# A change to a kernel

A Trainium2 kernel in raw Bass for eight cores. Each change is traced through the code before it is run; then its result is given, and at the end why.

## The inputs

From the reference program:

~~~python
D_MODEL = 1024
BATCH = 8
SEQ = 2048
DEPTH = 2
DEC_BATCH = 128
DEC_SEQ = 8
PAST_LEN = 16384
PAGE_SIZE = 128
GLA_HEADS = 4
GLA_KEY_DIM = D_MODEL // 2
GLA_VAL_DIM = D_MODEL
GLA_HEAD_K = GLA_KEY_DIM // GLA_HEADS
GLA_HEAD_V = GLA_VAL_DIM // GLA_HEADS
GLA_GATE_RANK = 16
GLA_GATE_NORMALIZER = 16.0
GLA_CHUNK = 64
POOL_WIDTH = D_MODEL // 2
POOL_WINDOWS = (2, 4, 8, 16)
POOL_GROUPS = 4
POOL_GROUP_DIM = POOL_WIDTH // POOL_GROUPS
POOL_HIST = 15
SG_WIDTH = D_MODEL // 2
SG_GROUPS = 4
SG_GROUP_DIM = SG_WIDTH // SG_GROUPS
SG_CHUNK = 128
N_BRANCHES = 3
D_FF = 4 * D_MODEL
EPS = 1e-6
SPLIT_SIZES = (GLA_KEY_DIM, GLA_KEY_DIM, GLA_VAL_DIM, GLA_VAL_DIM, GLA_GATE_RANK,
               POOL_WIDTH, SG_WIDTH, SG_WIDTH, N_BRANCHES * D_MODEL)
IN_COLS = 2 * GLA_KEY_DIM + 2 * GLA_VAL_DIM + GLA_GATE_RANK + POOL_WIDTH + 2 * SG_WIDTH + N_BRANCHES * D_MODEL
kernel_name = "hybrid_gla_pool_sgmlp_decode_step"
def setup_inputs(seed: int = 0) -> dict:
    key = jax.random.key(seed)
    ks = jax.random.split(key, 24)
    f32 = jnp.float32
    def nrm(k, shape, scale):
        return jax.random.normal(k, shape, f32) * scale
    return {
        "x_prompt": nrm(ks[0], (BATCH, SEQ, D_MODEL), 1.0),
        "x_sample": nrm(ks[1], (DEC_BATCH, DEC_SEQ, D_MODEL), 1.0),
        "state_gla": nrm(ks[2], (DEPTH, DEC_BATCH, GLA_HEADS, GLA_HEAD_K, GLA_HEAD_V), 1.0),
        "state_pool": nrm(ks[3], (DEPTH, DEC_BATCH, POOL_HIST, POOL_WIDTH), 1.0),
        "norm_mix": 1.0 + nrm(ks[4], (DEPTH, D_MODEL), 0.02),
        "w_in": nrm(ks[5], (DEPTH, D_MODEL, IN_COLS), D_MODEL ** -0.5),
        "w_gk2": nrm(ks[6], (DEPTH, GLA_GATE_RANK, GLA_KEY_DIM), GLA_GATE_RANK ** -0.5),
        "b_gk": nrm(ks[7], (DEPTH, GLA_KEY_DIM), 0.01),
        "gla_norm": 1.0 + nrm(ks[8], (DEPTH, GLA_HEAD_V), 0.02),
        "w_pool_mix": nrm(ks[9], (DEPTH, POOL_GROUPS, POOL_GROUP_DIM, POOL_GROUP_DIM), POOL_GROUP_DIM ** -0.5),
        "pool_scale": 1.0 + nrm(ks[10], (DEPTH, POOL_WIDTH), 0.02),
        "w_spatial": nrm(ks[11], (DEPTH, SG_GROUPS, SG_CHUNK, SG_CHUNK), SG_CHUNK ** -0.5),
        "b_spatial": 1.0 + nrm(ks[12], (DEPTH, SG_GROUPS, SG_CHUNK), 0.02),
        "w_br_a": nrm(ks[13], (DEPTH, GLA_VAL_DIM, D_MODEL), GLA_VAL_DIM ** -0.5),
        "w_br_b": nrm(ks[14], (DEPTH, POOL_WIDTH, D_MODEL), POOL_WIDTH ** -0.5),
        "w_br_c": nrm(ks[15], (DEPTH, SG_WIDTH, D_MODEL), SG_WIDTH ** -0.5),
        "w_out": nrm(ks[16], (DEPTH, D_MODEL, D_MODEL), D_MODEL ** -0.5),
        "norm_ffn": 1.0 + nrm(ks[17], (DEPTH, D_MODEL), 0.02),
        "w_ff1": nrm(ks[18], (DEPTH, D_MODEL, D_FF), D_MODEL ** -0.5),
        "w_ff2": nrm(ks[19], (DEPTH, D_FF, D_MODEL), D_FF ** -0.5),
        "norm_final": 1.0 + nrm(ks[20], (D_MODEL,), 0.02),
    }
~~~

## The kernel

This version passes the check below. Parts that the changes do not touch are left out, as marked.

~~~python
import numpy as np
import concourse.bass as bass
import concourse.mybir as mybir
from concourse.bass_utils import run_bass_kernel_spmd
F32 = mybir.dt.float32
BF16 = mybir.dt.bfloat16
AF = mybir.ActivationFunctionType
ALU = mybir.AluOpType
NCORES = 8
D = 1024
KT = 8
SEQ = 2048
DEPTH = 2
NSEQ_S = 16
LS = 8
# ... lines 16 to 18 left out
NSLOT = 7
WINDOWS = (2, 4, 8, 16)
NTILE = 17
NB = 4
T = 512
S = "S"
QSCALE = 128.0 ** -0.5
V_GLAN, V_BGK, V_PSC = 0, 4, 12
# ... lines 27 to 40 left out
def gla_main(l, b):
# ... lines 42 to 46 left out
    g = [("go", l, b, m) for m in range(8)]
    if b == 0:
        return [("vS", l, 0), v[0], v[1], ("glrS", l), ("glr", l, b), v[2], ("gateS", l), gate[0], v[3], ("gatexS", l), gx[0], gate[1], ("vS", l, 1), v[4], gx[1],
                v[5], v[6], v[7], ("kS", l), k[0], ("qS", l), q[0], gate[2], k[1], gx[2], q[1], gate[3], k[2], gx[3], q[2], k[3], q[3],
                ("goS", l, 0), g[0], g[1], g[2], ("sp1", l), g[3], ("goS", l, 1), g[4], ("sp2", l), g[5], ("prep", l), g[6], ("sp3", l, 0), g[7]]
# ... lines 52 to 68 stand in the diff
        if hp:
            out.append([("sp3", l, 1)])
# ... lines 71 to 98 stand in the diff
    out, n, left = [], 0, list(extra)
    for st in main:
        out.append(st)
        if st[0] in HEAVY:
            if n >= start and (n - start) % every == 0 and left:
                out += left.pop(0)
            n += 1
    for piece in left:
# ... lines 107 to 119 stand in the diff
        if l == 0:
# ... lines 121 to 137 stand in the diff
                if b == S:
                    for pi in range(3):
                        out += [("gtS", l, hf, pi), ("brS", l, hf, pi)]
                    continue
                for pi in range(3):
                    for m4 in range(4):
                        out += [("gt", l, hf, b, pi, m4), ("br", l, hf, b, pi, m4)]
                        if n == 0 and pi == 0:
# ... lines 146 to 156 stand in the diff
            if n < len(ffn):
                s, b = ffn[n]
                if b == S:
                    out += [("upS", l, s, 0), ("upS", l, s, 1)]
                else:
                    for m in range(KT):
                        out.append(("up", l, s, b, m))
                        if back and m in (2, 5):
                            out.append(back.pop(0))
            if n > 0:
                s, b = ffn[n - 1]
                for t in tiles(b):
                    out += [("dn", l, s, t, 0), ("dn", l, s, t, 1)]
# ... lines 170 to 181 stand in the diff
        self.eng = eng
        self.past = {}
    def wait_ge(self, sem, value):
        if value > self.past.get(id(sem), 0):
            self.eng.wait_ge(sem, value)
            self.past[id(sem)] = value
def build(counted):
    nc = bass.Bass("TRN2", target_bir_lowering=False)
    TT = timetable()
    def din(name, shape, dt=F32):
        return nc.dram_tensor(name, list(shape), dt, kind="ExternalInput").ap()
    def dout(name, shape):
        return nc.dram_tensor(name, list(shape), F32, kind="ExternalOutput").ap()
    def dtmp(name, shape, dt):
        return nc.dram_tensor(name, list(shape), dt, kind="Internal").ap()
# ... lines 197 to 213 left out
    vecs = din("vecs", [128, 20])
# ... lines 215 to 243 left out
    def sig(name, *key, by=1):
        total[name] = total.get(name, 0) + by
        value[(name,) + key] = total[name]
        return sem_of(name), by
    def at(name, *key):
        return sem_of(name), (0 if counted is None else counted["value"][(name,) + key])
# ... lines 250 to 253 left out
    def full(key):
        k, n = where(key)
        return sem_of("full%d" % k), n + 1
    def free(key):
        k, n = where(key)
        bank_frees[k] += 1
        return sem_of("free%d" % k), 1
    def freed(key):
        k, n = where(key)
        return sem_of("free%d" % k), n + 1
    def sbc(name, shape, dt=F32):
        return nc.alloc_sbuf_tensor(name, list(shape), dt)
    ps = nc.alloc_psum_tensor("ps", [128, 8, 512], F32)
    def bank(key):
        return ps[:, where(key)[0], :]
    vec_t = sbc("vec_t", [128, 20])
# ... lines 270 to 289 left out
    ssq = [sbc("ssq%d" % i, [128, 1]) for i in range(8)]
    wn = sbc("wn", [128, D])
# ... lines 292 to 294 left out
    W = RW + NSLOT * 8 * KB
    END = nc.sbuf_usable_end // 32 * 32
    assert W + 101 * KB <= END, (W + 101 * KB, END)
    def sba(name, shape, dt, kb):
        return nc.alloc_sbuf_tensor_at(name, list(shape), dt, offset=W + int(kb * KB))
    hnS = nc.alloc_sbuf_tensor_at("hnS", [128, KT, 128], BF16, offset=X0)
# ... lines 301 to 306 stand in the diff
        if t == 0:
            return hnS[:, :, :]
# ... lines 309 to 314 left out
    go = [sba("go%d" % p, [128, KT, T], BF16, (53, 16)[p]) for p in range(2)]
# ... lines 316 to 320 left out
    Sb = [sba("Sb%d" % h, [128, 256], BF16, 65 + 0.5 * h) for h in range(4)]
    sqg = [sba("sqg%d" % i, [128, 2, 128], BF16, 67 + i) for i in range(2)]
    tmp4 = [sba("tmp4_%d" % i, [128, 4, 128], F32, 69 + 2 * i) for i in range(2)]
    rsg = [sba("rsg%d" % i, [128, 256], F32, 73 + i) for i in range(2)]
# ... lines 325 to 334 left out
    goS = sba("goS", [128, KT, 128], BF16, 94)
# ... lines 336 to 338 left out
    sqgS = sba("sqgS", [128, 2, 128], BF16, 67.5)
    rsgS = sba("rsgS", [128, 256], F32, 85)
# ... lines 341 to 343 left out
    OBC = [sba("OBC%d" % i, [128, KT, T], BF16, (37, 0)[i]) for i in range(2)]
    vtk = sba("vtk", [128, 4, 512], BF16, 45)
    hst = sba("hst", [128, 2, 512], F32, 49)
    xfS = sba("xfS", [128, 4, NSEQ_S, 23], F32, 53)
# ... lines 348 to 351 left out
    OBS = sba("OBS", [128, KT, 128], BF16, 98)
# ... lines 353 to 355 left out
    sg = [sba("sg%d" % i, [128, T], F32, 85 + 2 * i) for i in range(2)]
# ... lines 357 to 361 left out
    hx = [sba("hx%d" % i, [128, D], BF16, (58, 24)[i]) for i in range(2)]
# ... lines 363 to 398 left out
    def pe_program():
# ... lines 400 to 420 left out
        def normed(stage, l, b):
# ... lines 422 to 435 left out
        def token_major(key, banks, w, rows_, kts=KT):
# ... lines 437 to 443 left out
        for st in TT:
# ... lines 445 to 456 left out
            elif kind == "T":
# ... lines 458 to 461 left out
                rows_ = {"i": xn, "o": hx, "f": fx}[stage][t % 2]
# ... lines 463 to 568 left out
            elif kind == "sp3":
                _, l, hp = st
# ... lines 571 to 580 left out
            elif kind == "smp":
                _, l, u = st
                hp, i = u // NSEQ_S, u % NSEQ_S
# ... lines 584 to 599 left out
            elif kind == "sN":
                _, l, hp = st
# ... lines 602 to 732 left out
    def act_program():
        act = Seq(nc.scalar)
# ... lines 735 to 747 stand in the diff
                _, stage, l, t = st
                s = ssq[t % 8]
                if stage == "i":
                    act.wait_ge(*at("x%d" % (t % NX), t))
                    src, junk = xt[t % NX], xj
                    if t == 7:
                        act.wait_ge(*at("tab", 0))
                elif stage == "o":
                    for hf in range(2):
                        act.wait_ge(*freed(("out", l, t, hf)))
                    src, junk = hB[t], hx[t % 2]
# ... lines 759 to 853 left out
            elif kind == "go":
# ... lines 855 to 860 left out
                A(out=go[b % 2][:, m, :], in_=bank(st), func=AF.Silu).then_inc(*free(st))
            elif kind == "goS":
# ... lines 863 to 866 left out
                act.wait_ge(*full(st))
# ... lines 868 to 880 stand in the diff
                    continue
                act.wait_ge(*freed(("kv", l, t, h2)))
                act.wait_ge(*full(("o", l, t, h2)))
                for i in range(2):
# ... lines 885 to 887 left out
                    A(out=Sb[h][:, :], in_=U[h][:, :], func=AF.Copy, scale=eblP[h][:, t + 1:t + 2]).then_inc(*sig("Sb", l, t, h))
            elif kind in ("N", "sN"):
# ... lines 890 to 902 stand in the diff
                A(out=r[:, :], in_=r[:, :], func=AF.Exp, scale=-0.5).then_inc(*sig("rsg", l, t, h2))
            elif kind == "smp":
# ... lines 905 to 916 stand in the diff
                    act.wait_ge(*at("U", l, 15, h))
                    A(out=U[h][:, :], in_=U[h][:, :], func=AF.Copy, scale=eblP[h][:, 16:17]).then_inc(*sig("ufin", l, h))
# ... lines 919 to 930 stand in the diff
                _, l, b, g = st
                if b == 0:
                    for h in range(4):
                        act.wait_ge(*freed(("q", l, NB - 1, h)))
                        act.wait_ge(*freed(("k", l, NB - 1, h)))
                        act.wait_ge(*at("ebl", l, NB - 1, h))
                else:
                    act.wait_ge(*at("pool", l, b - 1, 3, "end"))
# ... lines 939 to 1013 left out
            elif kind == "fin":
                t = st[1]
                s = ssq[t % 8]
                if t < NTILE - 1:
                    for hf in range(2):
                        act.wait_ge(*freed(("dn", 1, 3, t, hf)))
                    if t >= 8:
                        act.wait_ge(*at("final", t - 8))
                    else:
                        act.wait_ge(*at("normed", "o", 1, NTILE - 1))
                    if t == 0:
                        act.wait_ge(*full(("T", "o", 1, NTILE - 1)))
                    A(out=fj[:, :], in_=hB[t][:, :], func=AF.Square, accum_out=s[:, 0:1]).then_inc(*sig("sumsq", "y", t))
                    act.wait_ge(*at("sumsq", "y", t))
                    A(out=s[:, 0:1], in_=s[:, 0:1], func=AF.Ln, bias=EPS, scale=1.0 / D).then_inc(*sig("lnms", "y", t))
                    act.wait_ge(*at("lnms", "y", t))
# ... lines 1030 to 1036 stand in the diff
                    A(out=fj[:, 512:1024], in_=hB[t][:, 512:1024], func=AF.Square, accum_out=s1[:, 0:1]).then_inc(*sig("sumsq", "y1", t))
                    act.wait_ge(*at("sumsq", "y1", t))
                    act.wait_ge(*at("half", t))
                    A(out=s1[:, 0:1], in_=s1[:, 0:1], func=AF.Ln, bias=s0[:, 0:1], scale=1.0 / D).then_inc(*sig("lnms", "y", t))
                    act.wait_ge(*at("lnms", "y", t))
                    A(out=s1[:, 0:1], in_=s1[:, 0:1], func=AF.Exp, scale=-0.5).then_inc(*sig("rstd", "y", t))
    def dve_program():
        dve = Seq(nc.vector)
        V = nc.vector
# ... lines 1046 to 1050 left out
        def pool_adds(ev, l, key, src, g, nseq, L, dst):
            cur, lo = src, 0
            before = None
            if sums:
                dve.wait_ge(*at(*sums[-1]))
            sums.append((ev, l) + key + ("end",))
            for k, d in enumerate((1, 2, 4, 8)[:g + 1]):
                nx = pt[k % 2][:, 0:nseq * (15 + L)].rearrange("p (i t) -> p i t", i=nseq)
                n_ = 15 + L - lo - d
                if before is not None:
                    dve.wait_ge(*at(ev, l, *key, before))
                V.tensor_tensor(out=nx[:, :, lo + d:15 + L], in0=cur[:, :, lo + d:15 + L], in1=cur[:, :, lo:lo + n_], op=ALU.add).then_inc(*sig(ev, l, *key, k))
                before = k
                cur = nx
# ... lines 1065 to 1070 stand in the diff
        V.tensor_copy(out=ident_bf[:, :], in_=ident[:, :]).then_inc(*sig("identbf", 0))
        V.memset(wglr[:, :, :], 0.0).then_inc(*sig("zero", 0))
# ... lines 1073 to 1078 left out
        dve.wait_ge(*at("rst", 0))
        V.memset(rst[:, 0, 0:512:LS], 0.0).then_inc(*sig("rst", 1))
# ... lines 1081 to 1087 stand in the diff
                    for i in range(2):
                        dve.wait_ge(*freed(("wn0", i)))
                    if t == 2:
                        dve.wait_ge(*at("vecs", 0))
                        V.tensor_scalar(out=nbg[:, :], in0=vec_t[:, V_BGK:V_BGK + 8], scalar1=-1.0, scalar2=None, op0=ALU.mult).then_inc(*sig("nbg", 0))
                elif stage == "o":
                    src, dst = hB[t], hx[t % 2]
                    dve.wait_ge(*at("wn", 2 * l + 1))
                else:
                    src, dst = hB[t], fx[t % 2]
                    dve.wait_ge(*at("wn", 2 * l + 2))
# ... lines 1099 to 1103 left out
                V.scalar_tensor_tensor(out=dst[:, :], in0=src[:, :], scalar=ssq[t % 8][:, 0:1], in1=wn[:, :], op0=ALU.mult, op1=ALU.mult).then_inc(*sig("normed", stage, l, t))
# ... lines 1105 to 1157 left out
            elif kind == "A":
# ... lines 1159 to 1168 left out
                V.tensor_tensor(out=attT[t % 2][:, :, :], in0=bank(("att", l, t)).rearrange("p (h t) -> p h t", h=4),
# ... lines 1170 to 1175 stand in the diff
                    h = 2 * h2 + i
                    if t:
                        dve.wait_ge(*at("Sb", l, t - 1, h))
# ... lines 1179 to 1183 left out
                    z = V.scalar_tensor_tensor(out=U[h][:, :], in0=U[h][:, :], scalar=eblP[h][:, t:t + 1], in1=bank(key)[:, i * 256:(i + 1) * 256],
                                               op0=ALU.mult, op1=ALU.add)
                    if i == 0:
                        z.then_inc(*sig("U", l, t, h))
# ... lines 1188 to 1210 stand in the diff
                dve.wait_ge(*freed(("kS", l)))
                for h in range(4):
                    V.tensor_tensor(out=kd[:, h, :].rearrange("p (i t) -> p i t", t=LS), in0=kqS[:, 1, h, :].rearrange("p (i t) -> p i t", t=LS),
                                    in1=eblS[:, h, :].unsqueeze(2).broadcast_to([128, NSEQ_S, LS]), op=ALU.mult).then_inc(*sig("kd", l, h))
# ... lines 1215 to 1222 left out
            elif kind == "sp3":
                _, l, hp = st
# ... lines 1225 to 1228 left out
            elif kind == "smp":
                _, l, u = st
                hp, i = u // NSEQ_S, u % NSEQ_S
                if u + 1 < 2 * NSEQ_S:
# ... lines 1233 to 1235 left out
                    hp_ = n // NSEQ_S
                    V.tensor_scalar(out=km[n % 2][:, :], in0=ktokS[:, hp_ * 256:(hp_ + 1) * 256], scalar1=mcol[:, n % NSEQ_S:n % NSEQ_S + 1],
                                    scalar2=None, op0=ALU.mult).then_inc(*sig("km", l, n))
                key = ("kvS", l, u)
                dve.wait_ge(*full(key))
                for q in range(2):
                    z = V.scalar_tensor_tensor(out=Sf[u % NSF][:, q, :], in0=Sf[u % NSF][:, q, :], scalar=eblS[:, 2 * hp + q, i:i + 1],
# ... lines 1243 to 1251 stand in the diff
                dve.wait_ge(*at("vecs", 0))
                for g in range(4):
                    V.tensor_scalar(out=wpm[:, g, :], in0=wpm[:, g, :], scalar1=vec_t[:, V_PSC + l * 4 + g:V_PSC + l * 4 + g + 1], scalar2=None,
                                    op0=ALU.mult).then_inc(*sig("wpmS", l, g))
                dve.wait_ge(*at("cm", 0))
                dve.wait_ge(*at("wsT", l))
                V.tensor_tensor(out=wsT[:, :, :], in0=wsT[:, :, :], in1=cm[:, 0, :].unsqueeze(1).broadcast_to([128, 4, 128]), op=ALU.mult).then_inc(*sig("wsTm", l))
                dve.wait_ge(*at("rep", l))
                for g in range(4):
                    V.tensor_tensor(out=wsS[:, g, :].rearrange("p (i t) -> p i t", t=LS), in0=cm[:, 1, :].rearrange("p (i t) -> p i t", t=LS),
# ... lines 1262 to 1281 left out
            elif kind == "pl":
# ... lines 1283 to 1289 left out
                src = xf[:, g, :].unsqueeze(1)
                dst = OBC[b % 2][:, g, :].unsqueeze(1)
                cur, z = pool_adds("pool", l, (b, g), src, g, 1, T, dst)
                z.then_inc(*sig("pool", l, b, g, "end"))
                if b == 0:
                    dve.wait_ge(*at("invc", 0))
                    V.tensor_tensor(out=fix[:, :], in0=cur[:, 0, 15:31], in1=invc[:, g, :], op=ALU.mult).then_inc(*sig("fix", l, g))
# ... lines 1297 to 1310 stand in the diff
                dve.wait_ge(*freed(("uS", l)))
                V.tensor_tensor(out=OBS[:, 4:8, :], in0=bank(st).rearrange("p (g t) -> p g t", g=4), in1=OBS[:, 4:8, :], op=ALU.mult).then_inc(*free(st))
            elif kind == "sg":
# ... lines 1314 to 1318 left out
                V.tensor_tensor(out=uv, in0=bank(st).rearrange("p (g t) -> p g t", g=4), in1=uv, op=ALU.mult).then_inc(*free(st))
# ... lines 1320 to 1366 left out
            elif kind in ("up", "upS"):
# ... lines 1368 to 1379 left out
                else:
# ... lines 1381 to 1386 left out
                    rv = r[:, :].rearrange("p (m t) -> p m t", m=4)
                    V.tensor_tensor(out=aS[:, 4 * i:4 * i + 4, :], in0=rv, in1=rv, op=ALU.mult).then_inc(*sig("aS", l, s, i))
            elif kind == "dn":
# ... lines 1390 to 1393 left out
                if s == 0:
                    dve.wait_ge(*at("normed", "o", l, t))
                dve.wait_ge(*full(st))
                V.tensor_tensor(out=o, in0=o, in1=bank(st), op=ALU.add).then_inc(*free(st))
# ... lines 1398 to 1404 stand in the diff
                if t < NTILE - 1:
                    V.scalar_tensor_tensor(out=hB[t][:, :], in0=hB[t][:, :], scalar=ssq[t % 8][:, 0:1], in1=wn[:, :], op0=ALU.mult, op1=ALU.mult).then_inc(*sig("final", t))
                else:
                    for i in range(2):
                        c = slice(512 * i, 512 * i + 512)
                        V.scalar_tensor_tensor(out=hB[t][:, c], in0=hB[t][:, c], scalar=ssq[1][:, 0:1], in1=wn[:, c], op0=ALU.mult, op1=ALU.mult).then_inc(*sig("finalh", i))
# ... lines 1411 to 1416 stand in the diff
            pos = 0
            for src, kts in chunk_parts(l, nm):
                dst = ring[:, k, pos:pos + kts * 512].rearrange("p (k w) -> p k w", w=512)
                pos += kts * 512
                G.dma_start(out=dst, in_=src).then_inc(*sig("w%d" % k, c, by=16))
        after = {}
# ... lines 1423 to 1433 stand in the diff
            if kind == "layer":
                l = st[1]
                for h in range(4):
# ... lines 1437 to 1439 left out
                    G.memset(U[h][:, :], 0.0).then_inc(*sig("U0", l, h))
                if l:
                    pool.wait_ge(*full(("glr", l - 1, NB - 1)))
                    G.dma_start(out=wglr[:, :, 0:16], in_=w_glr[l]).then_inc(*sig("wglr", l, by=16))
# ... lines 1444 to 1449 left out
            elif kind == "gatexS":
                l = st[1]
                G.dma_start(out=wpm[:, :, :], in_=w_pmT[l].rearrange("g d c -> d g c")).then_inc(*sig("wpm", l, by=16))
                G.dma_start(out=bsp[0:1, :, :], in_=b_sp[l:l + 1]).then_inc(*sig("bsp", l, by=16))
                G.dma_start(out=bsS[0:1, :, :, :], in_=b_sp[l][:, 0:8].rearrange("(o g) t -> o g t", o=1).unsqueeze(2).broadcast_to([1, 4, NSEQ_S, LS])).then_inc(
                    *sig("bsS", l, by=16))
                G.dma_start(out=wsT[:, :, :], in_=w_spT[l].rearrange("g s t -> s g t")).then_inc(*sig("wsT", l, by=16))
            elif kind == "P":
# ... lines 1458 to 1473 stand in the diff
                    for t_ in (2, 3):
                        pool.wait_ge(*at("hst%d" % t_, 0))
                pool.wait_ge(*at("Sfld0", l, 0))
                G.tensor_copy(out=Sinb[0][:, :, :], in_=Sf[0][:, :, :]).then_inc(*sig("Sinb", l, 0))
            elif kind == "smp":
                _, l, u = st
                n = u + 1
                if n < 2 * NSEQ_S:
# ... lines 1482 to 1488 left out
    def sp_program():
        sp = Seq(nc.sync)
# ... lines 1491 to 1495 left out
        def sf_load(l, u):
            hp, i = u // NSEQ_S, u % NSEQ_S
# ... lines 1498 to 1531 left out
        for st in TT:
# ... lines 1533 to 1554 left out
            elif kind == "smp":
                _, l, u = st
                hp, i = u // NSEQ_S, u % NSEQ_S
# ... lines 1558 to 1577 left out
            elif kind == "phT":
                l = st[1]
                sp.wait_ge(*freed(st))
                dma(out=pool_p[l], in_=xptok[0:15, :]).then_inc(*sig("ppst", l, by=16))
            elif kind == "obst":
                _, l, b = st
                sp.wait_ge(*at("pool", l, b, 3, "end"))
                for j in range(4):
                    sp.wait_ge(*freed(("sg", l, b, j)))
                dma(out=OB_d[b][:, :, :], in_=OBC[b % 2][:, :, :]).then_inc(*sig("OBst%d" % (b % 2), l, b, by=16))
            elif kind == "ufin":
                l = st[1]
# ... lines 1590 to 1595 stand in the diff
                if b == S:
                    branch_load(l, hf, 1)
# ... lines 1598 to 1601 left out
                elif b == 3:
                    if hf == 0:
                        branch_load(l, 1, 0)
                    else:
                        for t in (0, 1):
                            h_load(l, t)
                        sp.wait_ge(*full(("brS", l, 1, 2)))
                        for t in (2, 3):
                            h_load(l, t)
                        sp.wait_ge(*full(("br", l, 1, 2, 2, 3)))
                        for t in (4, 5, 6, 7):
# ... lines 1613 to 1618 stand in the diff
                sp.wait_ge(*full(("br", l, 1, 3, 2, 3)))
                for t in (8, 9, 10, 11):
                    h_load(l, t)
                sp.wait_ge(*at("mg", l, 1, 3, 3))
                for t in (12, 13, 14, 15):
                    h_load(l, t)
            elif kind == "out" and st[2] == 5 and st[3] == 0:
                l = st[1]
                sp.wait_ge(*full(("out", l, 4, 1)))
                h_load(l, 16)
            elif kind == "up" and st[2:] == (0, 0, 7):
                l = st[1]
                sp.wait_ge(*at("normed", "o", l, NTILE - 1))
                dma(out=wn[:, :], in_=nrows[2 * l + 2:2 * l + 3, :].broadcast_to([128, D])).then_inc(*sig("wn", 2 * l + 2, by=16))
            elif kind == "norm" and st[1] == "f":
                _, _, l, t = st
# ... lines 1635 to 1641 stand in the diff
                    dma(out=rows(y_p, y_s, t), in_=hB[t][:, :]).then_inc(*sig("yst", t, by=16))
                else:
                    dst = rows(y_p, y_s, t)
                    for i in range(2):
                        sp.wait_ge(*at("finalh", i))
                        dma(out=dst[:, i * 512:(i + 1) * 512], in_=hB[t][:, i * 512:(i + 1) * 512]).then_inc(*sig("yst", t, i, by=16))
        for name in ("yst", "gpst", "pscopy", "psst", "sgvst", "ppst") + tuple("gst%d" % i for i in range(NSF)):
            sp.wait_ge(sem_of(name), total[name])
# ... lines 1650 to 1657 left out
    _, counted = build(None)
# ... lines 1659 to 1674 left out
def kernel(x_prompt, x_sample, state_gla, state_pool, norm_mix, w_in, w_gk2, b_gk, gla_norm,
# ... lines 1676 to 1681 left out
    vecs = np.zeros((128, 20), np.float32)
# ... lines 1683 to 1702 left out
    xpr, xsm, sg, spl = f(x_prompt), f(x_sample), f(state_gla), f(state_pool)
# ... lines 1704 to 1722 left out
~~~

## The check

Each version is built for the chip and then run in the instruction-level simulator with its race detector on. The run must end, and the outputs must be finite and agree with the reference within bounds. A version can fail by a data race, a semaphore race, a deadlock, NaN or inf, wrong values, a read of memory that it has not written, or a refusal by the build. The simulator fills memory that was never written with NaN and refuses most reads of bytes that still belong to an earlier tile.

## Change 1, to the kernel above

~~~diff
--- before.py
+++ after.py
@@ -52,17 +52,25 @@
     return [("glr", l, b), v[0], gate[0], v[1], gx[0], gate[1], v[2], gx[1]] + v[3:8] + \
            [k[0], q[0], gate[2], k[1], gx[2], q[1], gate[3], k[2], gx[3], q[2], k[3], q[3]] + g
 def scan_pieces(l, b):
+    wide = False
     out = []
     post = []
     for j in range(4):
         t = 4 * b + j
         out.append([("A", l, t)] + post)
+        if wide:
+            out.append([])
         out.append([("B", l, t, 0)])
         out.append([("Sb", l, t, 0), ("B", l, t, 1)])
-        out.append([("Sb", l, t, 1), ("N", l, t, 0), ("N", l, t, 1)])
-        post = [("P", l, t, 0), ("P", l, t, 1)]
-    out.append(post + [("h4st", l, b)])
-    return out
+        if wide:
+            out.append([("Sb", l, t, 1)])
+            out.append([("N", l, t, 0), ("P", l, t, 0)])
+        else:
+            out.append([("Sb", l, t, 1), ("N", l, t, 0), ("P", l, t, 0)])
+        post = [("N", l, t, 1), ("P", l, t, 1)]
+    if wide:
+        return out[:-1] + [out[-1] + post + [("h4st", l, b)]]
+    return out + [post, [("h4st", l, b)] + ([("ufin", l)] if b == NB - 1 else [])]
 def sample_pieces(l):
     out = []
     for hp in range(2):
@@ -71,28 +79,28 @@
         for i in range(NSEQ_S):
             out.append([("smp", l, hp * NSEQ_S + i)])
         out.append([])
-        out.append([("sN", l, hp)])
-        out.append([("sP", l, hp)])
+        out.append([("sN", l, hp), ("sP", l, hp)])
     return out
 HEAVY = ("v", "k", "q", "go", "xp", "u", "vv")
 def mix_main(l):
-    out = [("hT", l, g) for g in range(4)]
+    out = []
     late = []
     for b in range(NB):
         out.append(("xpre", l, b))
-        if b == 0:
+        out += [("xp", l, b, 0), ("xp", l, b, 1)] + late + [("xp", l, b, 2), ("xp", l, b, 3), ("xpost", l, b)]
+        if b == 1:
             out += [("xpS", l)]
-        out += [("xp", l, b, 0), ("xp", l, b, 1)] + late + [("xp", l, b, 2), ("xp", l, b, 3), ("xpost", l, b)]
-        if b == 0:
-            out += [("uS", l), ("xptT", l)]
         for g in range(4):
             out += [("u", l, b, g), ("pl", l, b, g)]
-        if b == 0:
-            out += [("vvS", l)]
-        out += [("vv", l, b, 0)]
-        if b == 0:
-            out += [("plS", l), ("sgS", l)]
-        out += [("vv", l, b, 1), ("sg", l, b, 0), ("vv", l, b, 2), ("sg", l, b, 1), ("vv", l, b, 3), ("sg", l, b, 2)]
+            if b == 1 and g == 1:
+                out += [("xptT", l)]
+            if b == 2:
+                out += [("plS", l, g)]
+        if b == 1:
+            out += [("hT", l, g) for g in range(4)] + [("uS", l), ("vvS", l)]
+        if b == 2:
+            out += [("sgS", l)]
+        out += [("vv", l, b, 0), ("vv", l, b, 1), ("sg", l, b, 0), ("vv", l, b, 2), ("sg", l, b, 1), ("vv", l, b, 3), ("sg", l, b, 2)]
         late = [("sg", l, b, 3), ("obst", l, b)]
     return out + [("phT", l)], late
 def weave(main, extra, start=0, every=1):
@@ -107,13 +115,9 @@
         out += piece
     return out
 def timetable():
-    out = [("wn0",)]
-    pend = None
-    for t in range(5):
-        out.append(("norm", "i", 0, t))
-        if t:
-            out.append(("T", "i", 0, t - 1))
-    out.append(("T", "i", 0, 4))
+    out = [("norm", "i", 0, 0), ("wn0",), ("hx", "i", 0, 0), ("T", "i", 0, 0)]
+    for t in range(1, 5):
+        out += [("norm", "i", 0, t), ("hx", "i", 0, t), ("T", "i", 0, t)]
     for l in range(DEPTH):
         out.append(("layer", l))
         first = gla_main(l, 0)
@@ -121,17 +125,20 @@
             ins = []
             for t in range(5, NTILE):
                 ins.append([("norm", "i", 0, t)] + ([("T", "i", 0, t - 1)] if t > 5 else []))
-                ins.append([])
-            ins[-1] = [("T", "i", 0, NTILE - 1)]
+                ins.append([("hx", "i", 0, t)])
+            ins.append([("T", "i", 0, NTILE - 1)])
             first = weave(first, ins)
+        else:
+            at_ = [i for i, st in enumerate(first) if st[0] == "v"]
+            first[at_[2]:at_[2]] = [("T", "f", 0, NTILE - 1)]
+            first[at_[0]:at_[0]] = [("T", "f", 0, NTILE - 2)]
         out += first
         rest = []
         for b in range(1, NB):
             rest.append(weave(gla_main(l, b), scan_pieces(l, b - 1)))
-        out += weave([st for part in rest for st in part], sample_pieces(l), 0, 2)
+        out += weave([st for part in rest for st in part], sample_pieces(l), 2, 2)
         mix, late = mix_main(l)
         out += weave(mix, scan_pieces(l, NB - 1))
-        out.append(("ufin", l))
         for hf in range(2):
             for n, b in enumerate((0, S, 1, 2, 3)):
                 out.append(("ld", l, hf, b))
@@ -146,11 +153,13 @@
                             if hf == 0 and m4 == 0:
                                 out += late
                             out.append(("pm", l, hf, m4))
-        order = list(range(NTILE))
-        for i, t in enumerate(order):
+        for t in range(NTILE):
             out += [("out", l, t, 0), ("out", l, t, 1), ("norm", "o", l, t)]
-            if i >= 2:
-                out.append(("T", "o", l, order[i - 2]))
+            if t >= 1:
+                out.append(("hx", "o", l, t - 1))
+            if t >= 2:
+                out.append(("T", "o", l, t - 2))
+        out.append(("hx", "o", l, NTILE - 1))
         back = [("T", "o", l, NTILE - 2), ("T", "o", l, NTILE - 1)]
         ffn = [(s, b) for s in range(4) for b in (S, 0, 1, 2, 3)]
         for n in range(len(ffn) + 1):
@@ -170,12 +179,18 @@
                     if s == 3:
                         if l + 1 < DEPTH:
                             out.append(("norm", "f", l, t))
-                            if t:
-                                out.append(("T", "f", l, t - 1))
+                            if t >= 1:
+                                out.append(("hx", "f", l, t - 1))
+                            if t >= 2:
+                                out.append(("T", "f", l, t - 2))
                         else:
                             out.append(("fin", t))
+                            if t >= 1:
+                                out.append(("finx", t - 1))
         if l + 1 < DEPTH:
-            out.append(("T", "f", l, NTILE - 1))
+            out.append(("hx", "f", l, NTILE - 1))
+        else:
+            out.append(("finx", NTILE - 1))
     return out
 class Seq:
     def __init__(self, eng):
@@ -301,6 +316,7 @@
     hnP = [nc.alloc_sbuf_tensor_at("hnP%d" % b, [128, KT, T], BF16, offset=X0 + (2 + 8 * b) * KB) for b in range(NB)]
     ring = nc.alloc_sbuf_tensor_at("wring", [128, NSLOT, 4096], BF16, offset=RW)
     tmp4S = wn[:, 0:512].rearrange("p (m t) -> p m t", m=4)
+    sq4 = wn[:, 512:1024].rearrange("p (m t) -> p m t", m=4)
     def hn(b):
         return hnS if b == S else hnP[b]
     def hn_tile(t):
@@ -735,13 +751,20 @@
         A = nc.scalar.activation
         branches = []
         ups = []
+        squared = []
+        def squares(key, l, t, h2):
+            if squared and squared[-1][0] == l:
+                act.wait_ge(*at("sqg", *squared[-1]))
+            else:
+                act.wait_ge(*(at("normed", "f", l - 1, NTILE - 1) if l else at("normed", "i", 0, NTILE - 1)))
+            squared.append((l, t, h2))
+            A(out=sq4, in_=bank(key).rearrange("p (m t) -> p m t", m=4), func=AF.Square).then_inc(*sig("osq", l, t, h2))
+        act.wait_ge(*at("one7", 0))
+        A(out=ssq[7][:, :], in_=ssq[7][:, :], func=AF.Ln).then_inc(*sig("tab", 0))
         for st in TT:
             kind = st[0]
             if kind == "wn0":
-                act.wait_ge(*at("one7", 0))
-                A(out=ssq[7][:, :], in_=ssq[7][:, :], func=AF.Ln).then_inc(*sig("tab", 0))
                 for i in range(2):
-                    act.wait_ge(*full(("wn0", 1)))
                     act.wait_ge(*full(("wn0", i)))
                     A(out=wn[:, i * 512:(i + 1) * 512], in_=bank(("wn0", i)), func=AF.Copy).then_inc(*free(("wn0", i)))
             elif kind == "norm":
@@ -868,13 +891,11 @@
                 A(out=goS[:, 4 * i:4 * i + 4, :], in_=bank(st).rearrange("p (m t) -> p m t", m=4), func=AF.Silu).then_inc(*free(st))
             elif kind == "B":
                 _, l, t, h2 = st
-                if t:
-                    act.wait_ge(*at("H4m", l, t - 1, h2))
-                elif l:
+                if t == 0 and l:
                     for t_ in (4, 5, 6, 7):
                         act.wait_ge(*at("hst%d" % t_, 0))
                 act.wait_ge(*full(("o", l, t, h2)))
-                A(out=tmp4[h2][:, :, :], in_=bank(("o", l, t, h2)).rearrange("p (m t) -> p m t", m=4), func=AF.Square).then_inc(*sig("osq", l, t, h2))
+                squares(("o", l, t, h2), l, t, h2)
             elif kind == "Sb":
                 _, l, t, h2 = st
                 if t == 15:
@@ -890,13 +911,13 @@
                 if kind == "N":
                     _, l, t, h2 = st
                     if t:
-                        act.wait_ge(*freed(("o", l, t - 1, h2)))
+                        act.wait_ge(*at("H4m", l, t - 1, h2))
                     r = rsg[h2]
                 else:
                     _, l, h2 = st
                     t, r = "S", rsgS
                     if h2:
-                        act.wait_ge(*freed(("oS", l, 0)))
+                        act.wait_ge(*at("goSm", l, 0))
                 act.wait_ge(*full(st))
                 A(out=r[:, :], in_=bank(st)[:, 0:256], func=AF.Ln, bias=EPS, scale=1.0 / 256).then_inc(*free(st))
                 act.wait_ge(*freed(st))
@@ -905,12 +926,8 @@
                 _, l, u = st
                 if u % NSEQ_S == NSEQ_S - 1:
                     hp = u // NSEQ_S
-                    if hp:
-                        act.wait_ge(*at("goSm", l, 0))
-                    else:
-                        act.wait_ge(*(at("normed", "f", l - 1, NTILE - 1) if l else at("normed", "i", 0, NTILE - 1)))
                     act.wait_ge(*full(("oS", l, hp)))
-                    A(out=tmp4S, in_=bank(("oS", l, hp)).rearrange("p (m t) -> p m t", m=4), func=AF.Square).then_inc(*sig("osq", l, "S", hp))
+                    squares(("oS", l, hp), l, "S", hp)
             elif kind == "ufin":
                 l = st[1]
                 for h in range(4):
@@ -919,12 +936,11 @@
             elif kind == "hT":
                 _, l, g = st
                 act.wait_ge(*full(st))
-                if g == 0:
-                    act.wait_ge(*at("H4st0", l, 2))
                 A(out=xfS[:, g, :, 0:15], in_=bank(st)[:, 0:240].rearrange("p (i r) -> p i r", r=15), func=AF.Copy).then_inc(*free(st))
             elif kind == "xpS":
                 l = st[1]
                 act.wait_ge(*full(st))
+                act.wait_ge(*at("H4st0", l, 2))
                 A(out=xfS[:, :, :, 15:23], in_=bank(st).rearrange("p (g i t) -> p g i t", g=4, t=LS), func=AF.Copy).then_inc(*sig("xfS", l))
                 A(out=xptok[:, :], in_=bank(st), func=AF.Copy).then_inc(*free(st))
             elif kind == "xp":
@@ -1030,7 +1046,7 @@
                     A(out=s[:, 0:1], in_=s[:, 0:1], func=AF.Exp, scale=-0.5).then_inc(*sig("rstd", "y", t))
                 else:
                     s0, s1 = ssq[0], ssq[1]
-                    act.wait_ge(*at("final", t - 1))
+                    act.wait_ge(*at("final", t - 7))
                     act.wait_ge(*freed(("dn", 1, 3, t, 0)))
                     A(out=fj[:, 0:512], in_=hB[t][:, 0:512], func=AF.Square, accum_out=s0[:, 0:1]).then_inc(*sig("sumsq", "y0", t))
                     act.wait_ge(*freed(("dn", 1, 3, t, 1)))
@@ -1065,6 +1081,19 @@
                 lo += d
             dve.wait_ge(*at(ev, l, *key, before))
             return cur, V.scalar_tensor_tensor(out=dst, in0=cur[:, :, 15:15 + L], scalar=1.0 / WINDOWS[g], in1=src[:, :, 15:15 + L], op0=ALU.mult, op1=ALU.subtract)
+        def gated(key, l, t, h2, g, dst, total_):
+            ov = bank(key).rearrange("p (h a t) -> p h a t", h=2, a=2)
+            gv = g.rearrange("p (h a) t -> p h a t", a=2)
+            dv = dst.rearrange("p (h a) t -> p h a t", a=2)
+            dve.wait_ge(*at("vecs", 0))
+            dve.wait_ge(*full(key))
+            dve.wait_ge(*at("osq", l, t, h2))
+            for a in range(2):
+                z = V.scalar_tensor_tensor(out=dv[:, :, a, :], in0=ov[:, :, a, :], scalar=vec_t[:, V_GLAN + l * 2 + a:V_GLAN + l * 2 + a + 1],
+                                           in1=gv[:, :, a, :], op0=ALU.mult, op1=ALU.mult)
+            z.then_inc(*free(key))
+            sq = sq4.rearrange("p (h a) t -> p h a t", a=2)
+            V.tensor_tensor(out=total_[:, :, :], in0=sq[:, :, 0, :], in1=sq[:, :, 1, :], op=ALU.add).then_inc(*sig("sqg", l, t, h2))
         V.memset(one_row[:, :], 1.0).then_inc(*sig("ones", 1))
         V.memset(ssq[7][:, :], 1.0).then_inc(*sig("one7", 0))
         dve.wait_ge(*at("ident", 0))
@@ -1081,7 +1110,7 @@
         V.memset(rst[:, 1, 0:512:128], 0.0).then_inc(*sig("rst", 2))
         for st in TT:
             kind = st[0]
-            if kind == "norm":
+            if kind == "hx":
                 _, stage, l, t = st
                 if stage == "i":
                     src, dst = xt[t % NX], xn[t % 2]
@@ -1170,6 +1199,7 @@
                                 in1=cm[:, 0, :].unsqueeze(1).broadcast_to([128, 4, 128]), op=ALU.mult).then_inc(*free(("att", l, t)))
             elif kind == "B":
                 _, l, t, h2 = st
+                b = t // 4
                 key = ("kv", l, t, h2)
                 dve.wait_ge(*full(key))
                 for i in range(2):
@@ -1188,23 +1218,14 @@
                     else:
                         z.then_inc(*free(key))
                         value[("U", l, t, h)] = total["U"]
-                sq = tmp4[h2][:, :, :].rearrange("p (h a) t -> p h a t", a=2)
-                dve.wait_ge(*at("osq", l, t, h2))
-                V.tensor_tensor(out=sqg[h2][:, :, :], in0=sq[:, :, 0, :], in1=sq[:, :, 1, :], op=ALU.add).then_inc(*sig("sqg", l, t, h2))
-            elif kind in ("P", "sP"):
-                if kind == "P":
-                    _, l, t, h2 = st
-                    key, r, t4 = ("o", l, t, h2), rsg[h2], tmp4[h2][:, :, :]
-                else:
-                    _, l, h2 = st
-                    t, key, r, t4 = "S", ("oS", l, h2), rsgS, tmp4S
-                ov = bank(key).rearrange("p (h a t) -> p h a t", h=2, a=2)
-                t4 = t4.rearrange("p (h a) t -> p h a t", a=2)
-                dve.wait_ge(*at("rsg", l, t, h2))
-                for a in range(2):
-                    z = V.scalar_tensor_tensor(out=t4[:, :, a, :], in0=ov[:, :, a, :], scalar=vec_t[:, V_GLAN + l * 2 + a:V_GLAN + l * 2 + a + 1],
-                                               in1=r[:, :].rearrange("p (h t) -> p h t", h=2), op0=ALU.mult, op1=ALU.mult)
-                z.then_inc(*free(key))
+                for m in range(4 * h2, 4 * h2 + 4):
+                    dve.wait_ge(*freed(("go", l, b, m)))
+                if t:
+                    dve.wait_ge(*at("H4m", l, t - 1, h2))
+                    dve.wait_ge(*full(("N", l, t - 1, h2)))
+                elif l:
+                    dve.wait_ge(*at("hst6", 0))
+                gated(("o", l, t, h2), l, t, h2, go[b % 2][:, 4 * h2:4 * h2 + 4, t % 4 * 128:(t % 4 + 1) * 128], tmp4[h2][:, :, :], sqg[h2])
             elif kind == "sp1":
                 l = st[1]
                 dve.wait_ge(*at("eblS", l))
@@ -1243,9 +1264,13 @@
                                                in1=bank(key)[:, q * 256:(q + 1) * 256], op0=ALU.mult, op1=ALU.add)
                 z.then_inc(*free(key))
                 if i == NSEQ_S - 1:
-                    sq = tmp4S.rearrange("p (h a) t -> p h a t", a=2)
-                    dve.wait_ge(*at("osq", l, "S", hp))
-                    V.tensor_tensor(out=sqgS[:, :, :], in0=sq[:, :, 0, :], in1=sq[:, :, 1, :], op=ALU.add).then_inc(*sig("sqg", l, "S", hp))
+                    dve.wait_ge(*freed(("goS", l, hp)))
+                    if hp:
+                        dve.wait_ge(*at("goSm", l, 0))
+                        dve.wait_ge(*full(("sN", l, 0)))
+                    else:
+                        dve.wait_ge(*(at("normed", "f", l - 1, NTILE - 1) if l else at("normed", "i", 0, NTILE - 1)))
+                    gated(("oS", l, hp), l, "S", hp, goS[:, 4 * hp:4 * hp + 4, :], tmp4S, sqgS)
             elif kind == "prep":
                 l = st[1]
                 dve.wait_ge(*at("wpm", l))
@@ -1297,14 +1322,13 @@
                     dve.wait_ge(*at("fix", l, g))
                     V.tensor_tensor(out=OBC[0][:, g, 0:16], in0=fix[:, :], in1=xf[:, g, 15:31], op=ALU.subtract).then_inc(*sig("pool", l, b, g, "end"))
             elif kind == "plS":
-                l = st[1]
+                _, l, g = st
                 dve.wait_ge(*at("xfS", l))
                 dve.wait_ge(*full(("kvS", l, 31)))
-                for g in range(4):
-                    dve.wait_ge(*freed(("hT", l, g)))
-                    dst = OBS[:, g, :].rearrange("p (i t) -> p i t", t=LS)
-                    _, z = pool_adds("plS", l, (g,), xfS[:, g, :, :], g, NSEQ_S, LS, dst)
-                    z.then_inc(*sig("plS", l, g, "end"))
+                dve.wait_ge(*freed(("hT", l, g)))
+                dst = OBS[:, g, :].rearrange("p (i t) -> p i t", t=LS)
+                _, z = pool_adds("plS", l, (g,), xfS[:, g, :, :], g, NSEQ_S, LS, dst)
+                z.then_inc(*sig("plS", l, g, "end"))
             elif kind == "sgS":
                 l = st[1]
                 dve.wait_ge(*full(st))
@@ -1398,7 +1422,7 @@
                 if l + 1 == DEPTH and s == 3 and t == NTILE - 1 and hf == 0:
                     dve.wait_ge(*at("sumsq", "y0", t))
                     V.tensor_scalar(out=ssq[0][:, 0:1], in0=ssq[0][:, 0:1], scalar1=1.0 / D, scalar2=EPS, op0=ALU.mult, op1=ALU.add).then_inc(*sig("half", t))
-            elif kind == "fin":
+            elif kind == "finx":
                 t = st[1]
                 dve.wait_ge(*at("wn", 4))
                 dve.wait_ge(*at("rstd", "y", t))
@@ -1411,6 +1435,9 @@
     def pool_program():
         pool = Seq(nc.gpsimd)
         G = nc.gpsimd
+        def headnorm(out, rows_, r):
+            rv = r[:, :].rearrange("p (h t) -> p h t", h=2).unsqueeze(2).broadcast_to([128, 2, 2, 128])
+            return G.tensor_tensor(out=out.rearrange("p (h a) t -> p h a t", a=2), in0=rows_.rearrange("p (h a) t -> p h a t", a=2), in1=rv, op=ALU.mult)
         def load(c):
             l, nm = c // NCH, CHUNKS[c % NCH]
             k = c % NSLOT
@@ -1423,11 +1450,11 @@
         for c, st in last_step.items():
             if c + NSLOT < DEPTH * NCH:
                 after.setdefault(st, []).append(c)
-        load(0)
         pool.wait_ge(*at("zero", 0))
         G.dma_start(out=wglr[:, :, 0:16], in_=w_glr[0]).then_inc(*sig("wglr", 0, by=16))
         G.dma_start(out=wgk2[:, :], in_=w_gk2[0]).then_inc(*sig("wgk2", 0, by=16))
-        for c in range(1, NSLOT):
+        pool.wait_ge(*at("x1", 1))
+        for c in range(NSLOT):
             load(c)
         for st in TT:
             kind = st[0]
@@ -1458,16 +1485,15 @@
                 _, l, t, h2 = st
                 b, j = t // 4, t % 4
                 gv = go[b % 2][:, 4 * h2:4 * h2 + 4, j * 128:(j + 1) * 128]
-                for m in range(4 * h2, 4 * h2 + 4):
-                    pool.wait_ge(*freed(("go", l, b, m)))
                 pool.wait_ge(*freed(("o", l, t, h2)))
-                G.tensor_tensor(out=gv, in0=tmp4[h2][:, :, :], in1=gv, op=ALU.mult).then_inc(*sig("H4m", l, t, h2))
+                pool.wait_ge(*at("rsg", l, t, h2))
+                headnorm(gv, tmp4[h2][:, :, :], rsg[h2]).then_inc(*sig("H4m", l, t, h2))
             elif kind == "sP":
                 _, l, hp = st
                 gv = goS[:, 4 * hp:4 * hp + 4, :]
-                pool.wait_ge(*freed(("goS", l, hp)))
                 pool.wait_ge(*freed(("oS", l, hp)))
-                G.tensor_tensor(out=gv, in0=tmp4S, in1=gv, op=ALU.mult).then_inc(*sig("goSm", l, hp))
+                pool.wait_ge(*at("rsg", l, "S", hp))
+                headnorm(gv, tmp4S, rsgS).then_inc(*sig("goSm", l, hp))
             elif kind == "sp3" and st[2] == 0:
                 l = st[1]
                 if l:
@@ -1590,6 +1616,8 @@
                 for h in range(4):
                     sp.wait_ge(*at("ufin", l, h))
                     dma(out=gla_p[l, h], in_=U[h][:, :]).then_inc(*sig("gpst", l, h, by=16))
+                for h2 in range(2):
+                    sp.wait_ge(*at("H4m", l, 15, h2))
                 branch_load(l, 0, 0)
             elif kind == "ld":
                 _, l, hf, b = st
@@ -1613,6 +1641,7 @@
                             h_load(l, t)
                 elif b == 0 and hf == 0:
                     sp.wait_ge(*at("goSm", l, 1))
+                    sp.wait_ge(*at("sqg", l, 15, 1))
                     dma(out=wn[:, :], in_=nrows[2 * l + 1:2 * l + 2, :].broadcast_to([128, D])).then_inc(*sig("wn", 2 * l + 1, by=16))
             elif kind == "out" and st[2] == 0 and st[3] == 0:
                 l = st[1]
@@ -1635,7 +1664,7 @@
                 for hf in range(2):
                     sp.wait_ge(*freed(("dn", l, 3, t, hf)))
                 dma(out=h_d[t][:, :], in_=hB[t][:, :]).then_inc(*sig("hst%d" % t, l, by=16))
-            elif kind == "fin":
+            elif kind == "finx":
                 t = st[1]
                 if t < NTILE - 1:
                     sp.wait_ge(*at("final", t))
~~~

### Trace

1. Hunks in order.
- `scan_pieces`: N/P reordered; `ufin` joins the last piece when b = 3; `wide` is False.
- `sample_pieces`: `sN` and `sP` share a piece.
- `mix_main`: `hT`, `xpS`, `xptT`, `uS`, `vvS`, `sgS` move to b = 1 or 2; `plS` is split by g.
- `timetable`: `norm` splits into `norm` (ACT) and `hx` (DVE), `fin` into `fin` and `finx`; two `T f` steps enter layer 1.
- `sq4` is a view of `wn[:, 512:1024]`.
- ACT: `squares` writes `sq4`; `tab` moves up; waits change in `B`, `N`/`sN`, `hT`/`xpS` and the last `fin`.
- DVE: `gated` writes `tmp4`/`tmp4S` and `sqg`; `P`/`sP` leave DVE.
- Pool: `headnorm` multiplies by `rsg`; ring loads wait for `x1`.
- SP: H4m waits in `ufin`, a sqg wait before the `wn` load, stores on `finx`.

2. Arithmetic. Formerly o·glan·rsg went to tmp4 and Pool multiplied by go. Now DVE computes o·glan·go and Pool multiplies by rsg: the same product. `rv` is [128,2,1,128] broadcast to [128,2,2,128], indexed (h, a, t), and r is (h t). The indices agree. `ov` is the only PSUM operand in `gated`, legal under the Trainium skill's PSUM page; Pool touches only tmp4, go, rsg and wn, all SBUF.

3. Is `sq4` protected, now a single buffer? For l = 0 the first `squares` waits `normed i 0 16`, DVE's last use of wn as norm weights; for l = 1 it waits `normed f 0 16`. Every later call waits `at("sqg", *squared[-1])`, raised after DVE's add has read `sq`. ACT and DVE both follow TT, so B(0,0), B(0,1), B(1,0) and the sample squares at u = 15 and 31 fall in one order. DVE waits `osq` before reading. The buffer closes.

4. The `wn` reload. `tmp4S` is read last by Pool at `goSm l 1`; `sq4` is read last at `sqg l 15 1`. The sample pieces all end before mix starts, so (15,1) is the last square. SP waits both before `dma(out=wn[:, :]`. Closed by `sp.wait_ge(*at("sqg", l, 15, 1))`.

5. tmp4, rsg and sqg reuse, middle trip t = 5, h2 = 1. DVE waits `H4m l 4 1` (Pool has read tmp4[1] and rsg[1]) and `full N l 4 1` (PE has read sqg[1]). ACT waits `H4m l 4 1` before writing rsg[1]. Pool waits `freed o` and `rsg`. The go read by DVE precedes the o release, which precedes Pool's write to the same go. At t = 0, l = 1 ACT waits hst4 to hst7 before osq, and DVE waits osq before it writes tmp4, besides its own hst6. The handoffs hold.

6. Can the scan stall? N(t,1) and P(t,1) now stand behind A(t+1). DVE's B(t+1,0) needs N(t,0) and P(t,0), in the preceding piece; B(t+1,1) needs N(t,1), which the A piece carries. Every awaited event stands earlier in TT. In the same B step, DVE needs ACT's square, and ACT needs only PE's o and an older sqg. No cycle.

7. Sample part. u = 15: DVE updates Sf, waits `goS`, then osq and `gated`; u = 31 additionally waits `goSm l 0` and `full sN l 0`, both in the [sN, sP] piece before hp = 1. ACT's sN at hp = 1 waits `goSm l 0` before overwriting rsgS. The dependencies point backwards.

8. Where does `ufin` land? scan_pieces gives 16 + 2 = 18 pieces, so the last follows heavy step 17. Mix has 12 heavy steps per b: b = 1 has xp at 12 to 15 and u at 16, 17. `ufin` follows u(1,1). `late` of b = 0, holding `obst l 0`, stands behind xp(1,1), step 13. SP therefore issues the OB store of block 0 before `branch_load(l, 0, 0)`, so a wait on that store would not block itself. U[h] is complete by `U l 15 h` for even h; for odd h the N steps of t = 15, which stand before `ufin` and follow `sqg`, show it. The body of branch_load and its destination are left out; a clash with buffers that mix still uses cannot be shown or excluded. The printed H4m waits cover the scan side.

9. xfS at 53 KB (5.75 KB) overlaps go[0] at 53 to 61 KB, last used for b = 2. The wait on `H4st0 l 2` left `hT`, but `xpS` now holds it, before its first xfS write, and in TT `xpS` comes before `hT`; ACT keeps program order. Is plS g early? It waits `xfS` and `freed hT g`, both of b = 1, while plS is in b = 2. pt is serialised by `sums`. sgS at b = 2 follows uS and vvS. `xptT` at b = 1, g = 1 follows xpS. These close; the drains of vvS and xptT are left out.

10. norm/hx. Stage i: hx(t) precedes T(t), and xn[t%2] is reused after T(t−2): hx 7 after T 5, which sits in the piece of norm 6. The 25th piece, T 16, lands after the 24 heavy steps, before rest. Stage o: norm t, hx t−1, T t−2; hx 16 and T 15, 16 (`back`) follow. Each T follows its hx. The junk write into hx[t%2] needs T(t−2); that T depends on hx(t−2) but on nothing of norm t, so it can run while ACT waits. Stage f: T 15 before the first v, T 16 before the third; v of b = 0 uses tiles 1 to 4, not tile 15 or 16. The placement of fx is left out.

11. fin. At t = 16 ssq[0] and ssq[1] last belonged to tiles 8 and 9; `final 9` covers both on the in-order DVE. DVE at dn(16,0) waits `sumsq y0`, which ACT raises after `final 9`, long past; finx 15 comes later and nothing waits for it there. A wait on final 15 would have locked, but `t - 7` avoids it. `fin` with t ≥ 8 waits final t−8, issued by finx in an earlier step.

12. Start. `tab` is raised before any step; the `wn0` drain now waits only its own `full`. The old code waited full of both before freeing either, so the two use different banks. Pool's wait on `x1` depends on SP's load alone. wglr and wgk2 keep their `zero` wait.

13. Forecast. All printed handoffs close. The riskiest new access is the square into `sq4` inside wn, closed by the `sqg` chain and the new SP wait. What stays open is the early branch_load and fx in layer 1, whose lines are left out. A pass is expected.

Verdict before the run: it passes the check (chance of passing: 70 in 100).

### Result

The version passed the check. It also gave the right result on a Trainium2 chip.

## Why change 1 passed

A near version failed with a data race:

~~~text
PsumBankConflict: PSUM bank conflict (core 0): DVE READ(ps) and the earlier Activation READ(ps) both use PSUM bank 5, partitions 0-31, and nothing orders them: the earlier instruction is Activation instruction #110 and engine DVE is only synchronized with Activation instructions through #108.
Prior Instruction I-16198 : ACT Activation out=[dt.float32@wn_set+512:[[1024, 128], [1, 512]]] in=[dt.float32@ps_set+2560:[[4096, 128], [1, 512]], 0, 1, 0] func=ActivationFunctionType.Square  update:S[osq]++1
[cut]
~~~

From that version to this one (the hunks that bear on the fault; 5 others are left out):

~~~diff
--- before.py
+++ after.py
@@ -1090,7 +1088,6 @@
             dve.wait_ge(*at("vecs", 0))
             dve.wait_ge(*full(key))
+            dve.wait_ge(*at("osq", l, t, h2))
             for a in range(2):
-                if a:
-                    dve.wait_ge(*at("osq", l, t, h2))
                 z = V.scalar_tensor_tensor(out=dv[:, :, a, :], in0=ov[:, :, a, :], scalar=vec_t[:, V_GLAN + l * 2 + a:V_GLAN + l * 2 + a + 1],
                                            in1=gv[:, :, a, :], op0=ALU.mult, op1=ALU.mult)
~~~

The easiest place to break is the `o` bank in `gated`. ACT reads it with `func=AF.Square` in `squares`, and DVE now reads the same bank itself as `in0=ov[:, :, a, :]`. Before the change, DVE read it in `P` only after `rsg`, which comes after the square through `sqg` and `N`.

Now `dve.wait_ge(*at("osq", l, t, h2))` stands above the `for a in range(2)` loop, so both DVE reads follow the square.

In the near version that wait sat under `if a:`, so before the a = 0 read the only wait on this use of the bank was `full(key)`, which PE raises. The message names ACT `#110`, a Square into `wn_set+512` from `ps_set+2560`. 2560/512 is bank 5, and DVE is synchronised with ACT only through `#108`. The part printed does not name the DVE instruction; in the printed lines the a = 0 `scalar_tensor_tensor` is the only read of the bank that does not stand behind `osq`.

The deciding rule, in the Trainium skill's PSUM page and in the message, is that two engines must not access one bank and quadrant at once, reads against reads included. `full(key)` orders PE before both readers, not the readers with each other.

The trace in hindsight. The forecast was right. Steps 3 and 5 quote the deciding wait ("DVE waits osq before reading", "before it writes tmp4"), but for `sq4` and `tmp4`. No step names ACT and DVE reading one PSUM bank, so the trace never checked the main risk.

Step 2: "Pool touches only tmp4, go, rsg and wn" is false; `sP` also uses `goS` and `rsgS`, both SBUF.

Step 6: "in the preceding piece" is false; within a block N(t,0) and P(t,0) stand two pieces before B(t+1,0), with the A piece between. At a block's end (t = 3, 7 or 11) N(t,1) and P(t,1) have a piece of their own before A(t+1), so "now stand behind A(t+1)" and "which the A piece carries" are false there. "ACT needs only PE's o and an older sqg" is false; a layer's first square waits on `normed`, and layer 1's t = 0 also on `hst4` to `hst7`.

Steps 8, 9, 10 and 12 rested partly on left-out lines. The pass settles the doubts over `branch_load` and `fx`.

To carry over. When a change makes a second engine read a PSUM bank directly, check that its first read waits for the other reader's completion, not only for the bank's `full`, since two reads of one bank and quadrant also conflict.
